# A change to a kernel

A Trainium2 kernel in raw Bass. Each change is traced through the code before it is run; then its result is given, and at the end why.

## The inputs

From the reference program:

~~~python
D_MODEL = 1024
BATCH = 1
SEQ = 256
DEPTH = 2
D_POOL = D_MODEL // 2
POOL_WINDOWS = (2, 4, 8, 16)
N_POOL_GROUPS = len(POOL_WINDOWS)
POOL_GROUP = D_POOL // N_POOL_GROUPS
D_ATTN = D_MODEL // 2
HEAD_DIM = 64
N_HEADS = D_ATTN // HEAD_DIM
DILATED_PATTERNS = ((128, 1), (512, 4), (2048, 16))
Q_BLOCK = 128
D_IN = D_POOL + 3 * D_ATTN
D_FF = 2816
N_EXPERTS = 8
TOP_K = 2
D_FF_EXPERT = 3584
EPS = 1e-6
N_DENSE = (DEPTH + 1) // 2
N_MOE = DEPTH // 2
D_MIX = D_MODEL
N_HEADS_A = 4
N_HEADS_B = 4
N_HEADS_C = D_MIX // HEAD_DIM - N_HEADS_A - N_HEADS_B
ROPE_DIM = HEAD_DIM // 4
ROPE_THETA = 500000.0
MOBA_BLOCK = 256
MOBA_TOPK = 3
DSA_TOPK = 256
IDX_HEADS = 8
IDX_DIM = 64
N_MOD = 9
RMS_EPS = 1e-6
NEG = -1e30
D_IN_2 = sum(SPLIT_SIZES)
_drawn_inputs = setup_inputs
def setup_inputs(seed=0):
    out = dict(first_inputs(seed))
    for name, value in second_inputs(seed + 1).items():
        if name != "x":
            out[name + "_2"] = value
    return out
def setup_inputs(seed=0):
    import zlib
    import numpy as np
    out = dict(_drawn_inputs(seed))
    spreads = {}
    factors = {'b_ada_2': 2.671, 'norm_g_2': 2.771, 'qk_g_2': 8.0, 'out_g_2': 4.263}
    for name, (base, spread) in spreads.items():
        noise = np.random.default_rng([zlib.crc32(name.encode()), seed]).standard_normal(out[name].shape)
        drawn = base * np.exp(spread * noise) if base else spread * noise
        out[name] = __import__('jax').numpy.asarray(drawn.astype(out[name].dtype))
    for name, factor in factors.items():
        out[name] = (out[name] * factor).astype(out[name].dtype)
    return out
~~~

## The kernel

This version passes the check below. Parts that the changes do not touch are left out, as marked.

~~~python
from contextlib import ExitStack
import concourse.bass as bass
import numpy as np
from concourse import mybir
P = 128
T = 256
D = 1024
KB = D // P
TT = T // P
D_FF = 2816
D_FFX = 3584
NE = 8
# ... lines 13 to 24 left out
CAP = 112
# ... lines 26 to 62 left out
for _n, _w in (("ident", P), ("headsel", KB * 16), ("spread", KB * P), ("rot", P), ("after", P),
               ("cmask0", P), ("cmask1", T),
               ("lmult0", P), ("lmult1", T), ("strict", T + P), ("cos", T), ("sin", T),
               ("invcnt", 4 * 16), ("iota", NE), ("slots", CAP)):
# ... lines 67 to 77 left out
def build(nc, x_in, wstream, astream, crow, wpool, wrouter, vectors, consts, out):
# ... lines 79 to 84 left out
    with ctx:
        def sb(name, shape, dtype=fp32):
            return ctx.enter_context(nc.sbuf_tensor(name, shape, dtype))
        def sem(name):
            return ctx.enter_context(nc.semaphore(name))
# ... lines 90 to 93 left out
        hT = sb("hT", [P, KB, T])
        cat = hT
        a_parts = sb("a_parts", [P, 2, KB, T], fp32r)
        a_hi, a_lo = a_parts[:, 0], a_parts[:, 1]
        sq = sb("sq", [P, KB, T])
# ... lines 99 to 102 left out
        vtok = sb("vtok", [P, TT, 1032])
        sm = sb("sm", [P, 4, T])
        st_l = [sq[:, 4 * i:4 * i + 3, :].rearrange("p k t -> p (k t)")[:, j * (T + P):(j + 1) * (T + P)]
                for i in range(2) for j in range(2)]
        sm2 = (sm, sq[:, 4:8, :])
        pT = sb("pT", [P, 4, TT, P])
# ... lines 109 to 112 left out
        select = (sb("select0", [P, P]), sq[:, 3, :])
# ... lines 114 to 117 left out
        hid_hi = sb("hid_hi", [P, 2, T], fp32r)
        hid_lo = sb("hid_lo", [P, 2, T], fp32r)
        ytok = proj[:, 0:2 * NE, :].rearrange("p (t j k) c -> p t j (k c)", t=TT, j=2)
# ... lines 121 to 126 stand in the diff
            "p (s n) -> p s n", s=ADA_SLOTS)
        silu_row = vtok[:, 0, 0:D]
        htok = vtok[:, :, 0:D]
        up_hi, up_lo = w_hi[:, :, 0:2 * D], w_lo[:, :, 0:2 * D]
        he_hi, he_lo = (w[:, :, 2 * D:3 * D].rearrange("p b (k c) -> p b k c", k=KB) for w in (w_hi, w_lo))
        ye = pT[:, :, :, :].rearrange("p a t c -> p (a t c)")
        wd_hi, wd_lo = (a.rearrange("p (b d) t -> p b (d t)", b=2) for a in (a_hi, a_lo))
        rt = sb("rt", [P, 12, TT, NE])
        wide = ctx.enter_context(nc.sbuf_tensor("wide", [P, 1], mybir.dt.int32))
        slot_of = ctx.enter_context(nc.sbuf_tensor("slot_of", [P, 2, TT], mybir.dt.int32))
        slot_rows = nc.dram_tensor("slot_rows", (NE * CAP, D), fp32).ap()
        slot_out = nc.dram_tensor("slot_out", (NE * CAP, D), fp32).ap()
# ... lines 139 to 148 left out
        wr = sb("wr", [P, KB, NE])
        def C(name):
            a, w = CONST[name]
            return cst[:, a:a + w]
# ... lines 153 to 155 left out
        ps = ctx.enter_context(nc.psum_tensor("ps", [P, 8, 512], fp32))
# ... lines 157 to 207 left out
        o_ready = sem("o_ready")
        o_copied = sem("o_copied")
        csq_ready = sem("csq_ready")
# ... lines 211 to 216 stand in the diff
        mask_ready = sem("mask_ready")
        pos_ready = sem("pos_ready")
        wide_ready = sem("wide_ready")
# ... lines 220 to 222 left out
        zero_outs = sem("zero_outs")
        slots_ready = sem("slots_ready")
        rows_out = sem("rows_out")
        rows_in = sem("rows_in")
        ye_out = sem("ye_out")
# ... lines 228 to 235 left out
        xg_ready = sem("xg_ready")
        xg_hi = sem("xg_hi")
        xg_lo = sem("xg_lo")
# ... lines 239 to 241 left out
        xdown_first = sem("xdown_first")
# ... lines 243 to 249 left out
        ye_ready = sem("ye_ready")
# ... lines 251 to 286 left out
        counts = {"dve": 0, "act": 0, "pool": 0}
        def after(engine, name, instruction):
            counts[name] += 1
            instruction.then_inc(chain[name], 1)
            engine.wait_ge(chain[name], counts[name])
        def gu_bank(c):
            return 4 + 2 * (c % 2)
        def chunks_before(f):
# ... lines 295 to 301 stand in the diff
            return lead, (n - 1 - lead) // NS
        def in_units(m):
            f, v = (IN1_F * FB, len(IN1_V) * TT) if m < 2 else (IN2_F * FB, len(IN2_V) * TT)
# ... lines 305 to 312 left out
        UNITS = []
        for tiles in IN_TILES:
            units = []
            for i, (kind, j) in enumerate(tiles):
                n = FB if kind == "f" else TT
# ... lines 318 to 321 left out
        def unit_tile(m, u):
            i, _, _, last = UNITS[m // 2][u]
# ... lines 324 to 363 left out
        def _(sp):
# ... lines 365 to 370 left out
            for dst, src in ((cst[:, :], consts), (wp[:, :, :], wpool), (wr[:, :, :], wrouter)):
# ... lines 372 to 388 left out
        def _(pool):
# ... lines 390 to 396 left out
            def norm(n):
                for i in range(3):
                    pool.wait_ge(sq_ready, KB * norm_at(n) + 2 * i + 2)
                    nc.gpsimd.tensor_tensor(sq[:, 2 * i, :], sq[:, 2 * i, :], sq[:, 2 * i + 1, :], ALU.add)\
# ... lines 401 to 414 left out
            def windows(m):
# ... lines 416 to 419 left out
                for i, step in enumerate((1, 2, 4, 8)):
                    dst = win[i % 2]
                    after(pool, "pool", nc.gpsimd.tensor_tensor(
                        dst[:, i:4, 16:16 + T], src[:, i:4, 16:16 + T],
                        src[:, i:4, 16 - step:16 - step + T], ALU.add))
                    after(pool, "pool", nc.gpsimd.tensor_scalar(
                        sq[:, i, 16:T], dst[:, i, 32:16 + T], 0.5 / step, None, ALU.mult))
                    after(pool, "pool", nc.gpsimd.tensor_tensor(
                        sq[:, i, 0:16], dst[:, i, 16:32], C("invcnt")[:, i * 16:(i + 1) * 16], ALU.mult))
                    src = dst
                nc.gpsimd.tensor_tensor(sq[:, 0:4, :], sq[:, 0:4, :], upad[:, :, 16:16 + T],
                                        ALU.subtract).then_inc(d_ready, 1)
            def ropes(m):
                n = len(PAIRS) * (m - 2)
                for i, (b, w) in enumerate(PAIRS):
                    pool.wait_ge(rot_ready, n + i + 1)
                    nc.gpsimd.tensor_tensor(proj[:, b:b + w, :], proj[:, b:b + w, :],
                                            C("cos").unsqueeze(1).broadcast_to([P, w, T]), ALU.mult)\
                        .then_inc(cos_ready, 1)
            def sticks(m):
                n = 8 * (m - 2)
                for h in range(10):
                    if h < 8:
                        pool.wait_ge(sp_ready, n + h + 1)
                        nc.gpsimd.tensor_tensor(st_d[:, h % 2, 2, :], st_d[:, h % 2, 0, :],
                                                C("strict"), ALU.mult).then_inc(spm_ready, 1)
                    if h > 1:
                        g = h - 2
                        pool.wait_ge(a_exp, n + g + 1)
                        nc.gpsimd.tensor_tensor(st_d[:, g % 2, 3, :], st_d[:, g % 2, 3, :],
                                                C("strict"), ALU.mult).then_inc(a_ready, 1)
            def zero_slots():
                nc.gpsimd.memset(zeros, 0.0).then_inc(zero_set, 1)
                pool.wait_ge(zero_set, 1)
                for e in range(1, NE):
                    pool.dma_start(slot_rows[e * CAP:(e + 1) * CAP, :], zeros[0:CAP, :]).then_inc(zero_rows, 16)
                pool.dma_start(slot_out[(NE - 1) * CAP:NE * CAP, :], zeros[0:CAP, :]).then_inc(zero_rows, 16)
            def zero_outputs():
                pool.wait_ge(zero_rows, 16 * NE)
                pool.dma_start(slot_out[0:(NE - 1) * CAP, :], slot_rows[CAP:NE * CAP, :]).then_inc(zero_outs, 16)
            def token_rows():
                pool.wait_ge(slots_ready, 2)
                pool.wait_ge(ht_copied, 4)
                pool.wait_ge(zero_outs, 16)
                for j in range(2):
                    for tt in range(TT):
                        nc.gpsimd.indirect_dma_start(
# ... lines 467 to 473 stand in the diff
                            ytok[:, tt, j, :], None, slot_out[:, :],
                            bass.IndirectOffsetOnAxis(ap=slot_of[:, j, tt:tt + 1], axis=0)).then_inc(rows_back, 16)
# ... lines 476 to 510 left out
        def _(act):
# ... lines 512 to 521 left out
            def inverse_root(dst, log, squares, eps, scale=1.0):
                after(act, "act", nc.scalar.activation(log, squares, ACT.Ln, scale=scale, bias=eps))
                return nc.scalar.activation(dst, log, ACT.Exp, scale=-0.5)
            def norm(n):
# ... lines 526 to 533 left out
                for k in range(KB):
                    if n:
                        act.wait_ge(x_ready, KB * (n - 1 - (n == 5)) + k + 1)
                    nc.scalar.activation(sq[:, k, :], xT[:, k, :], ACT.Square,
# ... lines 538 to 546 left out
                if n == 3:
                    act.wait_ge(both_squares, 1)
                    after(act, "act", nc.scalar.activation(both[:, KB:2 * KB], both[:, 0:KB], ACT.Ln))
# ... lines 550 to 556 left out
                if n < 3:
                    split_input(f"n{n}", hT, h_ready, KB * n)
                elif n >= 5:
                    for k in range(KB):
# ... lines 561 to 565 left out
                        nc.scalar.activation(a_hi[:, k, :], sq[:, k, :], ACT.Identity, bias=shift)\
                            .then_inc(ah_ready, 1)
                        if n == 5:
                            nc.scalar.activation(hT[:, k, :], xT[:, k, :], ACT.Square).then_inc(final_sq, 1)
# ... lines 570 to 708 left out
            def mixer1(m):
                in_copies(m, end=14)
                def between(i):
# ... lines 712 to 718 left out
                    if i == 1:
                        act.wait_ge(z_copied, 2 * (m + 1))
                        nc.scalar.activation(sq[:, 0:4, :], cat[:, 0:4, :], ACT.Square).then_inc(csq_ready, 1)
# ... lines 722 to 727 left out
            def mixer2(m):
                in_copies(m)
                for h in range(10):
                    n = 8 * (m - 2) + h
                    if h < 8:
# ... lines 733 to 737 left out
                        after(act, "act", nc.scalar.activation(term, z, ACT.Abs))
                        after(act, "act", nc.scalar.activation(term, term, ACT.Exp, scale=-1.0))
# ... lines 740 to 809 left out
            def down_hi(n, r):
                s, n_in = moe_tile(n)
                act.wait_ge(tile_in[s], r * (16 * FX // NS) + n_in)
                nc.scalar.activation(wd_hi[:, n % 2, :], ring[:, s, UP:TILE], ACT.Copy).then_inc(xdown_hi, 1)
            def moe_first():
                act.wait_ge(split_used, SPLITS[MOE_STAGE])
# ... lines 816 to 824 stand in the diff
                        c = e * FX + r * NS + j
                        act.wait_ge(gu_wide, c + 1)
                        act.wait_ge(hid_wide, c + 1)
                        nc.scalar.activation(sg[:, j % 2, :], ps[:, 4 + j % 2, 0:T], ACT.Silu)\
                            .then_inc(sg_wide, 1)
            def tokens(n_e, r, half, bank):
                act.wait_ge(xg_ready, r * 2 + (2 * n_e + half + 1))
                nc.scalar.activation(he_hi[:, n_e % 2, 4 * half:4 * half + 4, 0:CAP],
                                     ps[:, bank, 0:4 * CAP].rearrange("p (k c) -> p k c", k=4), ACT.Copy)\
                    .then_inc(xg_hi, 1)
            def moe_fast():
                def expert(n_e, r, last=False):
                    for c in range(FX):
# ... lines 838 to 840 left out
                        nc.scalar.activation(sg[0:CAP, n % 2, 0:P], ps[0:CAP, 4 + n % 2, 0:P], ACT.Silu)\
# ... lines 842 to 844 left out
                        if not (last and c == FX - 1):
                            act.wait_ge(xdown_done, r * FX + (n + 2))
                            down_hi(n + 1, r)
                        act.wait_ge(xturn_ready, r * FX + (n + 3))
                        nc.scalar.activation(hid_hi[:, n % 2, 0:CAP], ps[:, 6, 0:CAP], ACT.Copy)\
                            .then_inc(xhid_hi, 1)
                        if not (last and c >= FX - 2):
                            up_hi_half(n + 2, r, 1)
# ... lines 853 to 870 stand in the diff
                                tokens(n_e + 1, r, half, 7)
                        if n_e == 0 and c == TURN + 1:
                            act.wait_ge(gp_ready, 1)
                            nc.scalar.activation(scatter[0:CAP, :], ps[0:CAP, 7, 0:T], ACT.Copy).then_inc(gp_copied, 1)
                expert(0, 0)
                for n_e in range(1, NE - 1):
# ... lines 877 to 883 stand in the diff
            def moe():
                tokens(0, 0, 0, 6)
                tokens(0, 0, 1, 7)
                act.wait_ge(wide_ready, 1)
# ... lines 888 to 898 left out
            norm(3)
            moe_first()
            for i in range(4):
# ... lines 902 to 907 stand in the diff
            for l in range(2):
                norm(5 + 3 * l)
                ffn(2 + 2 * l, FF)
# ... lines 911 to 915 left out
        def _(dve):
# ... lines 917 to 924 left out
            def norm(n):
# ... lines 926 to 944 left out
                def scaled(k):
                    if n < 4:
                        g = V("norm_ffn" if n % 2 else "norm_mix", (n // 2) * KB + k)
                        nc.vector.scalar_tensor_tensor(hT[:, k, :], xT[:, k, :], g, norm_s[:, 1, :],
                                                       ALU.mult, ALU.mult).then_inc(h_ready, 1)
                    else:
                        by = both[:, 2 * KB + k:2 * KB + k + 1] if n == 5 else gs[:, n - 5, k:k + 1]
                        nc.vector.scalar_tensor_tensor(sq[:, k, :], xT[:, k, :], by, norm_s[:, 1, :],
                                                       ALU.mult, ALU.mult).then_inc(normed, 1)
                def rest(k):
                    dve.wait_ge(ah_ready, KB * e + k + 1)
                    if n >= 5:
                        dve.wait_ge(normed, KB * (n - 5) + k + 1)
                        at = s_at(k)
                        nc.vector.scalar_tensor_tensor(
                            a_lo[:, k, :], sq[:, k, :], mod[:, (n - 5) // 3, at:at + 1], a_hi[:, k, :],
                            ALU.add, ALU.subtract).then_inc(as_ready, 1)
                    else:
                        dve.wait_ge(h_ready, KB * n + k + 1)
                        nc.vector.tensor_tensor(a_lo[:, k, :], hT[:, k, :], a_hi[:, k, :],
# ... lines 965 to 1086 left out
            def mixer2(m):
# ... lines 1088 to 1180 left out
                def meanwhile(i):
# ... lines 1182 to 1184 left out
                    for tt in range(TT):
                        sc = select[tt][:, 0:P * (tt + 1)]
                        after(dve, "dve", nc.vector.tensor_scalar(sc, sc, 2 * NEG * 1e7, -NEG,
                                                                  ALU.is_le, ALU.mult))
                        after(dve, "dve", nc.vector.scalar_tensor_tensor(sc, sc, NEG, C(f"cmask{tt}"),
                                                                         ALU.add, ALU.add))
                softmax_units(m, [C("cmask0"), C("cmask1"), select[0][:, :], select[1]], meanwhile)
# ... lines 1192 to 1253 left out
            def both_norms():
                g = V("final", 0, KB)
                after(dve, "dve", nc.vector.tensor_tensor(both[:, 0:KB], g, g, ALU.mult))
                nc.vector.tensor_scalar(both[:, 0:KB], both[:, 0:KB], EPS, 1.0 / D, ALU.add, ALU.mult)\
                    .then_inc(both_squares, 1)
                after(dve, "dve", nc.vector.tensor_tensor(both[:, 2 * KB:3 * KB], gs[:, 0, :], g, ALU.mult))
                after(dve, "dve", nc.vector.tensor_scalar(both[:, 3 * KB:3 * KB + 1], V("eps"), EPS, None, ALU.mult))
# ... lines 1261 to 1267 left out
            def up_lo_half(n, r, half):
                s, _ = moe_tile(n)
                dve.wait_ge(xup_hi, r * (2 * FX) + (2 * n + half + 1))
                at = slice(half * D, (half + 1) * D)
                nc.vector.tensor_tensor(up_lo[:, n % 2, at], ring[:, s, at], up_hi[:, n % 2, at],
                                        ALU.subtract).then_inc(xup_lo, 1)
            def down_lo(n, r, signal):
                s, _ = moe_tile(n)
# ... lines 1276 to 1287 stand in the diff
                    nc.vector.tensor_tensor(
                        diag.rearrange("p (t c) -> p t c", t=TT),
                        C("ident").unsqueeze(1).broadcast_to([P, TT, P]),
                        rt[:, 3, :, bass.ds(e, 1)].broadcast_to([P, TT, P]), ALU.mult).then_inc(diag_wide, 1)
# ... lines 1292 to 1314 left out
            def tokens(n_e, r, half, bank):
                dve.wait_ge(xg_hi, r * 2 + (2 * n_e + half + 1))
                at = slice(4 * half, 4 * half + 4)
                nc.vector.tensor_tensor(he_lo[:, n_e % 2, at, 0:CAP],
                                        ps[:, bank, 0:4 * CAP].rearrange("p (k c) -> p k c", k=4),
                                        he_hi[:, n_e % 2, at, 0:CAP], ALU.subtract).then_inc(xg_lo, 1)
            def moe_fast():
                dve.wait_ge(xdown_first, 1)
                dve.sem_inc(tile_used, 1)
                def spot(e, tt):
                    nc.vector.tensor_scalar(gplace[:, tt, 0:CAP], C("slots"), rt[:, 1, tt, e:e + 1],
                                            rt[:, 3, tt, e:e + 1], ALU.is_equal, ALU.mult).then_inc(gplace_ready, 1)
                def mix(tt, j):
                    if j == 0:
                        dve.wait_ge(rows_back, 16 * 4)
                        nc.vector.tensor_scalar(ytok[:, tt, 0, :], ytok[:, tt, 0, :], rt[:, 9, tt, 0:1], None,
                                                ALU.mult).then_inc(scaled_row, 1)
                    else:
                        dve.wait_ge(scaled_row, tt + 1)
                        nc.vector.scalar_tensor_tensor(ytok[:, tt, 0, :], ytok[:, tt, 1, :], rt[:, 10, tt, 0:1],
# ... lines 1335 to 1341 left out
                def expert(n_e, r, last=False):
                    for c in range(FX):
# ... lines 1344 to 1346 left out
                        nc.vector.tensor_tensor(hid[0:CAP, n % 2, 0:P], sg[0:CAP, n % 2, 0:P], ps[0:CAP, 4 + n % 2, P:2 * P],
                                                ALU.mult).then_inc(xmul_ready, 1)
                        if not (last and c >= FX - 2):
                            up_lo_half(n + 2, r, 0)
                        if not (last and c == FX - 1):
                            down_lo(n + 1, r, tile_used)
                        dve.wait_ge(xhid_hi, r * FX + (n + 1))
                        nc.vector.tensor_tensor(hid_lo[:, n % 2, 0:CAP], ps[:, 6, 0:CAP], hid_hi[:, n % 2, 0:CAP],
                                                ALU.subtract).then_inc(xhid_lo, 1)
                        if not (last and c >= FX - 2):
                            up_lo_half(n + 2, r, 1)
                        for half in range(2):
                            if last and c == TURN_BACK[half] + 1:
# ... lines 1360 to 1367 stand in the diff
                for n_e in range(1, NE - 1):
                    expert(n_e, 0)
                expert(NE - 1, 0, last=True)
# ... lines 1371 to 1374 left out
                    dve.sem_inc(x_ready, KB // 2)
            def moe():
                dve.sem_inc(xmul_ready, 2)
# ... lines 1378 to 1391 stand in the diff
                d, e2, g1, g2 = (rt[:, i, :, 0:1] for i in (7, 8, 9, 10))
                idx = rt[:, 11, :, 0:1]
# ... lines 1394 to 1401 stand in the diff
                    after(dve, "dve", nc.vector.tensor_scalar(t0, t0, 1000.0, None, ALU.mult))
                    tt_(t0, t0, iota, ALU.add)
# ... lines 1404 to 1416 stand in the diff
                    t0, ps[:, 7, 0:TT * NE].rearrange("p (t e) -> p t e", t=TT)))
                for tt in range(TT):
                    nc.vector.tensor_scalar(place[:, tt, 0:CAP], C("slots"), rt[:, 1, tt, 0:1],
                                            rt[:, 0, tt, 0:1], ALU.is_equal, ALU.mult)\
                        .then_inc(place_ready, 1)
# ... lines 1422 to 1436 stand in the diff
                    tt_(own, onehot, t1, ALU.mult)
# ... lines 1438 to 1450 stand in the diff
                after(dve, "dve", nc.vector.tensor_tensor(mod_all[:, cols], mod_all[:, cols],
                                                          V("b_ada", g * ADA_PER, ADA_PER), ALU.add))
                for n in ((0,), (1, 2), (3,), (4, 5))[g]:
# ... lines 1454 to 1471 left out
            residual(1)
            norm(2)
            both_norms()
# ... lines 1475 to 1481 stand in the diff
                norm(5 + 3 * l)
                ffn(2 + 2 * l, FF)
                if l == 0:
# ... lines 1485 to 1493 left out
        def _(pe):
            mm = nc.tensor.matmul
            pe.wait_ge(x_loaded, 16 * 2)
            pe.wait_ge(const_set, 4)
            def mm3(o, stationary, moving, start, stop):
                mm(o, stationary[0], moving[0], start=start, stop=False, skip_group_check=True)
                mm(o, stationary[0], moving[1], start=False, stop=False, skip_group_check=True)
                return mm(o, stationary[1], moving[0], start=False, stop=stop, skip_group_check=True)
# ... lines 1502 to 1509 left out
            def norm(n):
                for i, k in enumerate((0, 2, 6, 4, 7)):
# ... lines 1512 to 1515 left out
                    ins = mm(SS[:, 0:T], ones[:, :], sq[:, k, :], start=i == 0, stop=i == 4)
                ins.then_inc(ss_ready, 1)
                if n in HEADS:
                    for _ in range(8):
                        mm(ps[:, 7, 0:T], ones[:, :], xT[:, 0, :] if n == 0 else C("cos"), start=True, stop=True)
            def final_sum():
                for k in range(KB):
                    pe.wait_ge(final_sq, k + 1)
                    ins = mm(ps[:, FINAL_BANK, 0:T], ones[:, :], hT[:, k, :], start=k == 0, stop=k == KB - 1)
# ... lines 1525 to 1530 left out
            def wait_h(n, k):
                pe.wait_ge(h_ready, KB * n + k + 1)
# ... lines 1533 to 1568 left out
            def early_scores(m, n):
# ... lines 1570 to 1575 left out
                if n == 14:
                    pe.wait_ge(d_ready, m + 1)
                    for g in range(4):
                        ins = mm(ps[:, 6 + g // 2, (g % 2) * T:(g % 2 + 1) * T], wp[:, 4 * m + g, :],
# ... lines 1580 to 1758 left out
            def mixer2(m, n):
# ... lines 1760 to 1764 left out
                def logits(h):
# ... lines 1766 to 1770 left out
                    mm(z[:, 0:T], proj[r:r + HD, 17 + b, 0:P], proj[r:r + HD, 13 + b, :],
                       start=True, stop=True)
                    mm(z[:, T:T + P], proj[r:r + HD, 17 + b, P:T], proj[r:r + HD, 13 + b, P:T],
                       start=True, stop=True).then_inc(zt_ready, 1)
                def weigh(h):
# ... lines 1776 to 1783 left out
                    mm(o[:, 0:T], vtok[:, 0, v0:v0 + HD], st_d[:, nn % 2, 3, 0:T], start=True, stop=False)
                    mm(o[:, P:T], vtok[:, 1, v0:v0 + HD], st_d[:, nn % 2, 3, T:T + P], start=False,
# ... lines 1786 to 1788 left out
                for h in range(10):
# ... lines 1790 to 1795 left out
                    if h < 8:
# ... lines 1797 to 1802 left out
                        mm(a[:, 0:T], C("after"), spm[:, 0:T], start=True, stop=False)
                        mm(a[:, P:T], ones[:, :], spm[:, T:T + P], start=False, stop=True)
                        mm(a[:, T:T + P], C("after"), spm[:, T:T + P], start=True, stop=True)\
# ... lines 1806 to 1810 left out
            def ffn(f, n, norm_n):
                base, stage = chunks_before(f), FFN_STAGE[f]
                q0 = SPLITS[stage]
                def up(c, r=0):
# ... lines 1815 to 1818 left out
                    for k, g in [(k, g) for k in range(KB) for g in range(2)] if c < 2 else \
# ... lines 1820 to 1829 left out
                        mm(ps[:, bank, :], hi, a_parts[:, :, k, :], start=k == 0, stop=k == KB - 1,
                           skip_group_check=True)
                        ins = mm(ps[:, bank, 0:T], lo, a_hi[:, k, :], start=False, stop=k == KB - 1,
# ... lines 1833 to 1855 left out
                    up(c)
                    down(c - 1)
                up(n - 1)
# ... lines 1859 to 1872 stand in the diff
                        ins = nc.tensor.transpose(ps[:, 4 + i % 2, j * P:(j + 1) * P],
                                                  hT[:, 4 * (i % 2) + j, (i // 2) * P:(i // 2 + 1) * P],
                                                  C("ident"))
                    ins.then_inc(ht_ready, 1)
                pe.wait_ge(mask_ready, 1)
                m0, m1 = rt[:, 0, 0, :], rt[:, 0, 1, :]
                before = C("strict")[:, 0:P]
                mm(ps[:, 7, 0:NE], before, m0, start=True, stop=True)
                mm(ps[:, 7, NE:2 * NE], before, m1, start=True, stop=False)
                mm(ps[:, 7, NE:2 * NE], ones[:, :], m0, start=False, stop=True)
                mm(ps[:, 7, 2 * NE:3 * NE], ones[:, :], m0, start=True, stop=False)
                mm(ps[:, 7, 2 * NE:3 * NE], ones[:, :], m1, start=False, stop=True).then_inc(pos_ready, 1)
                pe.wait_ge(ht_copied, 4)
            def moe_wide():
                t0 = STARTS[MOE_STAGE]
                def up(j, c, n_in):
# ... lines 1889 to 1892 left out
                    for g in range(2):
                        for k in range(KB):
                            ins = mm(ps[:, 4 + b, g * T:(g + 1) * T], w[:, k, g, :], hT[:, k, :],
                                     start=k == 0, stop=k == KB - 1)
                    ins.then_inc(gu_wide, 1)
                def down(j, c, first=False):
# ... lines 1899 to 1901 left out
                    for d in range(KB):
                        ins = mm(Y[:, d, :], w[:, d, :], hid[:, b, :], start=first and d % 2 == 0,
                                 stop=False, skip_group_check=True)
                    ins.then_inc(tile_used, 1)
                with nc.tensor.Fori(0, NE) as e:
                    pe.wait_ge(diag_wide, e + 1)
                    for tt in range(TT):
                        ins = mm(ps[:, 6, tt * P:(tt + 1) * P], ones[:, :], diag[:, tt * P:(tt + 1) * P],
# ... lines 1910 to 1924 left out
            def gather(half, bank):
                for k in range(4 * half, 4 * half + 4):
                    for tt in range(TT):
                        ins = mm(ps[:, bank, (k % 4) * CAP:(k % 4 + 1) * CAP], htok[:, tt, k * P:(k + 1) * P],
                                 place[:, tt, 0:CAP], start=tt == 0, stop=tt == TT - 1)
                ins.then_inc(xg_ready, 1)
            def moe_fast():
                def turn(n, r):
                    pe.wait_ge(xmul_ready, r * FX + (n + 3))
                    pe.wait_ge(xhid_lo, r * FX + (n + 2))
                    nc.tensor.transpose(ps[:, 6, 0:CAP], hid[0:CAP, n % 2, 0:P], C("ident")[0:CAP, 0:CAP]).then_inc(xturn_ready, 1)
                def up(n, r, first=False):
                    b, n_e = n % 2, n // FX
                    pe.wait_ge(xmul_ready, r * FX + (n + 1))
                    for k in range(KB):
                        if k % 4 == 0:
                            pe.wait_ge(xup_lo, r * (2 * FX) + (2 * n + k // 4 + 1))
                            if n % FX == 0:
                                pe.wait_ge(xg_lo, r * 2 + (2 * n_e + k // 4 + 1))
# ... lines 1944 to 1946 left out
                        ins = mm3(ps[0:CAP, 4 + b, 0:T], (he_hi[:, n_e % 2, k, 0:CAP], he_lo[:, n_e % 2, k, 0:CAP]),
                                  (up_hi[:, b, at], up_lo[:, b, at]), k == 0, k == KB - 1)
                    ins.then_inc(xup_done, 1)
                def down(n, r):
# ... lines 1951 to 1953 left out
                    for i, (h, w) in enumerate(((hid_hi, wd_hi), (hid_hi, wd_lo), (hid_lo, wd_hi))):
                        for half in range(2):
                            ins = mm(ps[0:CAP, bank + half, :], h[:, b, 0:CAP], w[:, b, half * D // 2:(half + 1) * D // 2],
                                     start=c == 0 and i == 0, stop=c == FX - 1 and i == 2, skip_group_check=True)
                    ins.then_inc(xdown_done, 1)
                def turn_rows(n_e, half):
                    for k in range(4 * half, 4 * half + 4):
                        ins = nc.tensor.transpose(ps[:, 7, (k % 4) * CAP:(k % 4 + 1) * CAP],
                                                  rows[0:CAP, k * P:(k + 1) * P], C("ident")[0:CAP, 0:CAP])
                    ins.then_inc(xg_ready, 1)
                def turn_back(half, bank):
                    for d in range(4 * half, 4 * half + 4):
                        for tt in range(TT):
                            at = (d % 2) * T + tt * P
                            ins = nc.tensor.transpose(ps[:, bank + d % 4 // 2, at:at + P],
                                                      ytok[:, tt, 0, d * P:(d + 1) * P], C("ident"))
                    ins.then_inc(ys_ready, 1)
                def scatter_half(half, bank):
                    for d in range(4 * half, 4 * half + 4):
                        ins = mm(ps[:, bank + d % 4 // 2, (d % 2) * T:(d % 2 + 1) * T], ye[0:CAP, d * P:(d + 1) * P],
                                 scatter[0:CAP, :], start=d % 2 == 0, stop=True, skip_group_check=True)
                    ins.then_inc(ys_ready, 1)
                def expert(n_e, r, last=False):
                    for c in range(FX):
# ... lines 1978 to 1982 left out
                        if n_e > 1 and c == 0:
                            pe.wait_ge(ye_ready, 2 * (n_e - 1))
                        down(n, r)
                        for half in range(2):
                            if last and c == TURN_BACK[half]:
                                pe.wait_ge(mixed_ready, TT)
                                pe.wait_ge(ye_ready, 2 * n_e)
                                if half:
                                    pe.wait_ge(ys_added, 2)
                                turn_back(half, 2 * ((n_e - 1) % 2))
                            if not last and c == GATHER[half]:
# ... lines 1994 to 2006 stand in the diff
                            ins.then_inc(gp_ready, 1)
                pe.sem_inc(xdown_done, 2)
# ... lines 2009 to 2014 left out
                pe.wait_ge(ye_ready, 2 * NE)
# ... lines 2016 to 2018 left out
            def moe():
                pe.wait_ge(place_ready, TT)
                gather(0, 6)
                pe.wait_ge(wide_ready, 1)
# ... lines 2023 to 2055 left out
def _constants():
# ... lines 2057 to 2062 left out
    put("ident", np.eye(P))
# ... lines 2064 to 2076 left out
    put("after", (i[:, None] > i[None, :]).astype(np.float32))
    for tt in range(TT):
# ... lines 2079 to 2095 left out
    put("invcnt", np.broadcast_to(np.concatenate([1.0 / np.minimum(t[:16] + 1, w) for w in (2, 4, 8, 16)]),
                                  (P, 4 * 16)))
    put("iota", np.broadcast_to(np.arange(NE), (P, NE)))
    put("slots", np.broadcast_to(np.arange(CAP), (P, CAP)))
# ... lines 2100 to 2155 left out
~~~

## The check

Each version is built for the chip and then run in the instruction-level simulator with its race detector on. The run must end, and the outputs must be finite and agree with the reference within bounds. A version can fail by a data race, a semaphore race, a deadlock, NaN or inf, wrong values, a read of memory that it has not written, or a refusal by the build. The simulator fills memory that was never written with NaN and refuses most reads of bytes that still belong to an earlier tile. The race detector takes semaphore waits and drains, with what follows from them, as order. Queue order serves between TensorE's matmuls and transposes, except in the row-tile case below; on another engine it does not order a compute instruction's write after an earlier compute instruction's read, whatever the distance. It also counts as data races, when nothing orders them, two engines on one PSUM bank and 32-partition quadrant, reads included; two matmuls from different row tiles of one tiling mode into one bank and quadrant; and two Pool instructions in which different Q7 cores both read or both write the same 16 partitions, the cores being counted from each operand's start partition. A wait on an engine's compute instruction covers its earlier compute instructions. Most reads of SBUF or PSUM bytes last written under another tensor's name are refused, padding included.

## Change 1, to the kernel above

~~~diff
--- before.py
+++ after.py
@@ -121,6 +121,7 @@
         diag, gate = proj[:, 2 * NE, :], proj[:, 2 * NE + 1, :]
         place, gplace = (sq[:, i, :].rearrange("p (t c) -> p t c", t=TT) for i in range(2))
         scatter = sq[:, 2, :]
+        logit_row = sq[0:NE, 3, :]
         rows = sq[:, 4:8, :].rearrange("p k t -> p (k t)")
         zeros = sm[:, :, :].rearrange("p k t -> p (k t)")
         ada_w = proj[:, 0:ADA_SLOTS * D // T, :].rearrange("p k t -> p (k t)").rearrange(
@@ -211,6 +212,8 @@
         css_ready = sem("css_ready")
         cat_root = sem("cat_root")
         cat_ready = sem("cat_ready")
+        logit_rows = sem("logit_rows")
+        logit_copied = sem("logit_copied")
         logit_ready = sem("logit_ready")
         route_exp_in = sem("route_exp_in")
         route_exp = sem("route_exp")
@@ -295,7 +298,10 @@
             return f * FF - (FF if f > 1 else 0)
         def moe_tile(n):
             return (STARTS[MOE_STAGE] + n) % NS, 16 * ((STARTS[MOE_STAGE] + n) // NS + 1)
-        GATHER, MIX, TURN_BACK, TURN = (8, 11), 8, (14, 17), 14
+        GATHER, MIX, TURN_BACK, TURN = (20, 23), 14, (20, 23), 14
+        PIECE = 16
+        PIECES = CAP // PIECE
+        ALL_IN = 16 * PIECES
         UP = 2 * KB * P
         def ffn_loop(n):
             lead = 2 + (n - 3) % NS
@@ -467,7 +473,7 @@
                             slot_rows[:, :], bass.IndirectOffsetOnAxis(ap=slot_of[:, j, tt:tt + 1], axis=0),
                             htok[:, tt, :], None).then_inc(rows_out, 16)
                 pool.wait_ge(rows_out, 16 * 4)
-                pool.wait_ge(ye_out, 16 * (NE - 1))
+                pool.wait_ge(ye_out, ALL_IN * (NE - 1))
                 for tt in range(TT):
                     for j in range(2):
                         nc.gpsimd.indirect_dma_start(
@@ -816,9 +822,8 @@
                 for n in range(2):
                     for half in range(2):
                         up_hi_half(n, 0, half)
-                down_hi(0, 0)
             def moe_wide():
-                for _ in range(NE - 1):
+                for _ in range(PIECES * (NE - 1)):
                     act.sem_inc(ye_out, 16)
                 with nc.scalar.Fori(0, NE) as e, nc.scalar.Fori(0, FX // NS) as r:
                     for j in range(NS):
@@ -853,18 +858,24 @@
                         if n_e and c < 2:
                             act.wait_ge(xdown_done, r * FX + (n_e * FX + 2))
                             if n_e > 1 and c == 0:
-                                act.wait_ge(ye_out, 16 * (n_e - 1))
+                                act.wait_ge(ye_out, ALL_IN * (n_e - 1))
                             nc.scalar.activation(ye[0:CAP, c * 512:(c + 1) * 512],
                                                  ps[0:CAP, 2 * ((n_e - 1) % 2) + c, :], ACT.Copy).then_inc(ye_ready, 1)
-                        if n_e and c == 2:
-                            act.wait_ge(ye_ready, 2 * n_e)
-                            act.wait_ge(zero_outs, 16)
-                            act.dma_start(slot_out[(n_e - 1) * CAP:n_e * CAP, :], ye[0:CAP, :]).then_inc(ye_out, 16)
-                        if not last and c == 3:
-                            act.wait_ge(rows_out, 16 * 4)
-                            if n_e:
-                                act.wait_ge(xg_ready, 2 * n_e + 2)
-                            act.dma_start(rows[0:CAP, :], slot_rows[(n_e + 1) * CAP:(n_e + 2) * CAP, :])\
+                        if n_e and 2 <= c < 2 + PIECES:
+                            if c == 2:
+                                act.wait_ge(ye_ready, 2 * n_e)
+                                act.wait_ge(zero_outs, 16)
+                            a = PIECE * (c - 2)
+                            act.dma_start(slot_out[(n_e - 1) * CAP + a:(n_e - 1) * CAP + a + PIECE, :],
+                                          ye[a:a + PIECE, :]).then_inc(ye_out, 16)
+                        if not last and 10 <= c < 10 + PIECES:
+                            if c == 10:
+                                act.wait_ge(rows_out, 16 * 4)
+                                if n_e:
+                                    act.wait_ge(xg_ready, 2 * n_e + 2)
+                            a = PIECE * (c - 10)
+                            act.dma_start(rows[a:a + PIECE, :],
+                                          slot_rows[(n_e + 1) * CAP + a:(n_e + 1) * CAP + a + PIECE, :])\
                                 .then_inc(rows_in, 16)
                         for half in range(2):
                             if not last and c == GATHER[half] + 1:
@@ -877,7 +888,7 @@
                     expert(n_e, 0)
                 expert(NE - 1, 0, last=True)
                 act.wait_ge(xdown_done, NE * FX + 2)
-                act.wait_ge(ye_out, 16 * (NE - 1))
+                act.wait_ge(ye_out, ALL_IN * (NE - 1))
                 for c in range(2):
                     nc.scalar.activation(ye[0:CAP, c * 512:(c + 1) * 512], ps[0:CAP, 2 * ((NE - 1) % 2) + c, :], ACT.Copy)\
                         .then_inc(ye_ready, 1)
@@ -902,6 +913,7 @@
                 act.wait_ge(ht_ready, i + 1)
                 nc.scalar.activation(htok[:, i // 2, (i % 2) * 512:(i % 2 + 1) * 512], ps[:, 4 + i % 2, :],
                                      ACT.Copy).then_inc(ht_copied, 1)
+            down_hi(0, 0)
             act.wait_ge(route_exp_in, 1)
             nc.scalar.activation(rt[:, 8, :, 0:1], rt[:, 7, :, 0:1], ACT.Exp).then_inc(route_exp, 1)
             moe()
@@ -1276,12 +1288,9 @@
                 dve.wait_ge(xdown_hi, r * FX + (n + 1))
                 nc.vector.tensor_tensor(wd_lo[:, n % 2, :], ring[:, s, UP:TILE], wd_hi[:, n % 2, :],
                                         ALU.subtract).then_inc(signal, 1)
-            def moe_first():
-                for n in range(2):
-                    for half in range(2):
-                        up_lo_half(n, 0, half)
-                down_lo(0, 0, xdown_first)
             def moe_wide():
+                slots()
+                gates()
                 dve.sem_inc(hid_wide, 2)
                 dve.sem_inc(y_added, 1)
                 with nc.vector.Fori(0, NE) as e:
@@ -1360,8 +1369,12 @@
                                 add(0, half, 2 * ((n_e - 1) % 2))
                             if not last and c == GATHER[half] + 1:
                                 tokens(n_e + 1, r, half, 7)
-                        if n_e == 0 and 2 <= c < 2 + TT:
-                            spot(NE - 1, c - 2)
+                        if n_e == 0 and c == 1:
+                            slots()
+                        if n_e == 0 and c == 4:
+                            gates()
+                        if n_e == 0 and 6 <= c < 6 + TT:
+                            spot(NE - 1, c - 6)
                         if last and MIX <= c < MIX + 2 * TT:
                             mix(*divmod(c - MIX, 2))
                 expert(0, 0)
@@ -1378,14 +1391,18 @@
                 dve.sem_inc(xhid_lo, 2)
                 dve.sem_inc(ys_added, 1)
                 tokens(0, 0, 0, 6)
+                up_lo_half(1, 0, 1)
                 tokens(0, 0, 1, 7)
-                gates()
+                down_lo(0, 0, xdown_first)
                 is_wide = nc.vector.value_load(wide[0:1, 0:1], min_val=0, max_val=1)
                 with nc.vector.If(is_wide == 0):
                     moe_fast()
                 with nc.vector.Else():
                     moe_wide()
             def router():
+                dve.wait_ge(logit_rows, 1)
+                nc.vector.tensor_copy(logit_row, ps[0:NE, 6, 0:T]).then_inc(logit_copied, 1)
+                up_lo_half(0, 0, 0)
                 dve.wait_ge(logit_ready, 1)
                 lg, t0, t1, oh1, oh2 = (rt[:, i, :, :] for i in range(5))
                 m1, m2 = rt[:, 5, :, 0:1], rt[:, 6, :, 0:1]
@@ -1394,8 +1411,6 @@
                 iota = C("iota").unsqueeze(1).broadcast_to([P, TT, NE])
                 def bc(a):
                     return a.broadcast_to([P, TT, NE])
-                def tt_(o, a, b, op):
-                    after(dve, "dve", nc.vector.tensor_tensor(o, a, b, op))
                 def first_max(mx, onehot):
                     after(dve, "dve", nc.vector.tensor_reduce(mx, lg, AX, ALU.max))
                     tt_(t0, lg, bc(mx), ALU.is_lt)
@@ -1404,13 +1419,14 @@
                     after(dve, "dve", nc.vector.tensor_reduce(idx, t0, AX, ALU.min))
                     tt_(onehot, iota, bc(idx), ALU.is_equal)
                 after(dve, "dve", nc.vector.tensor_copy(
-                    lg, ps[:, 6, 0:TT * NE].rearrange("p (t e) -> p t e", t=TT)))
+                    lg, ps[:, 6, T:T + TT * NE].rearrange("p (t e) -> p t e", t=TT)))
                 first_max(m1, oh1)
                 after(dve, "dve", nc.vector.tensor_scalar(t1, oh1, TAKEN, None, ALU.mult))
                 tt_(lg, lg, t1, ALU.add)
                 first_max(m2, oh2)
                 nc.vector.tensor_tensor(lg, oh1, oh2, ALU.add).then_inc(mask_ready, 1)
                 nc.vector.tensor_tensor(d, m2, m1, ALU.subtract).then_inc(route_exp_in, 1)
+                up_lo_half(0, 0, 1)
                 dve.wait_ge(mask_ready, 1)
                 dve.wait_ge(pos_ready, 1)
                 after(dve, "dve", nc.vector.tensor_copy(
@@ -1422,15 +1438,13 @@
                 after(dve, "dve", nc.vector.tensor_reduce(m1[:, 0, :], ps[:, 7, TT * NE:(TT + 1) * NE], AX, ALU.max))
                 nc.vector.tensor_scalar(wide[:, :], m1[:, 0, :], CAP + 0.5, None, ALU.is_gt)\
                     .then_inc(wide_ready, 1)
-            def gates():
+                up_lo_half(1, 0, 0)
+                dve.wait_ge(wide_ready, 1)
+            def tt_(o, a, b, op):
+                after(dve, "dve", nc.vector.tensor_tensor(o, a, b, op))
+            def slots():
                 t0, t1, oh1, oh2, own = (rt[:, i, :, :] for i in (1, 2, 3, 4, 6))
-                e2, g1, g2, idx = (rt[:, i, :, 0:1] for i in (8, 9, 10, 11))
                 iota = C("iota").unsqueeze(1).broadcast_to([P, TT, NE])
-                def bc(a):
-                    return a.broadcast_to([P, TT, NE])
-                def tt_(o, a, b, op):
-                    after(dve, "dve", nc.vector.tensor_tensor(o, a, b, op))
-                dve.wait_ge(route_exp, 1)
                 after(dve, "dve", nc.vector.tensor_scalar(t1, t0, CAP - 1.0, None, ALU.min))
                 after(dve, "dve", nc.vector.scalar_tensor_tensor(t1, iota, float(CAP), t1, ALU.mult, ALU.add))
                 for j, onehot in enumerate((oh1, oh2)):
@@ -1438,13 +1452,19 @@
                     after(dve, "dve", nc.vector.tensor_reduce(rt[:, 5, :, 1 + j:2 + j], own, AX, ALU.add))
                     nc.vector.tensor_scalar(slot_of[:, j, :].unsqueeze(2), rt[:, 5, :, 1 + j:2 + j], 0.0, None, ALU.add)\
                         .then_inc(slots_ready, 1)
+            def gates():
+                oh1, oh2 = (rt[:, i, :, :] for i in (3, 4))
+                e2, g1, g2, idx = (rt[:, i, :, 0:1] for i in (8, 9, 10, 11))
+                def bc(a):
+                    return a.broadcast_to([P, TT, NE])
+                dve.wait_ge(slots_ready, 2)
+                dve.wait_ge(route_exp, 1)
                 after(dve, "dve", nc.vector.tensor_scalar(idx, e2, 1.0, None, ALU.add))
                 after(dve, "dve", nc.vector.reciprocal(g1, idx))
                 tt_(g2, e2, g1, ALU.mult)
                 tt_(oh1, oh1, bc(g1), ALU.mult)
                 tt_(oh2, oh2, bc(g2), ALU.mult)
                 tt_(oh1, oh1, oh2, ALU.add)
-                dve.wait_ge(wide_ready, 1)
             def modulation(g):
                 cols = slice(g * ADA_PER, (g + 1) * ADA_PER)
                 dve.wait_ge(ada_used, (g + 1) * ADA_PER)
@@ -1475,7 +1495,6 @@
             mixer1(1)
             residual(2)
             norm(3)
-            moe_first()
             router()
             moe()
             for l in range(2):
@@ -1859,14 +1878,17 @@
                 down(n - 2)
                 down(n - 1)
             def router():
-                for tt in range(TT):
-                    for k in range(KB):
-                        if tt == 0:
-                            wait_h(3, k)
-                        ins = mm(ps[:, 6, tt * NE:(tt + 1) * NE], hT[:, k, tt * P:(tt + 1) * P],
-                                 wr[:, k, :], start=k == 0, stop=k == KB - 1)
-                ins.then_inc(logit_ready, 1)
+                for k in range(KB):
+                    wait_h(3, k)
+                    ins = mm(ps[0:NE, 6, 0:T], wr[:, k, :], hT[:, k, :], start=k == 0, stop=k == KB - 1)
+                ins.then_inc(logit_rows, 1)
                 for i in range(4):
+                    if i == 2:
+                        pe.wait_ge(logit_copied, 1)
+                        for tt in range(TT):
+                            ins = nc.tensor.transpose(ps[:, 6, T + tt * NE:T + (tt + 1) * NE],
+                                                      logit_row[:, tt * P:(tt + 1) * P], C("ident")[0:NE, 0:NE])
+                        ins.then_inc(logit_ready, 1)
                     if i >= 2:
                         pe.wait_ge(ht_copied, i - 1)
                     for j in range(4):
@@ -1994,13 +2016,13 @@
                                 if half:
                                     pe.wait_ge(xg_lo, r * 2 + (2 * n_e + 3))
                                 else:
-                                    pe.wait_ge(rows_in, 16 * (n_e + 1))
-                                    if n_e == 1:
+                                    pe.wait_ge(rows_in, ALL_IN * (n_e + 1))
+                                    if n_e == 0:
                                         pe.wait_ge(gp_copied, 1)
                                 turn_rows(n_e + 1, half)
                         if n_e == 0 and c == TURN:
                             pe.wait_ge(gplace_ready, TT)
-                            pe.wait_ge(xg_lo, 4)
+                            pe.wait_ge(xg_lo, 2)
                             for tt in range(TT):
                                 ins = nc.tensor.transpose(ps[0:CAP, 7, tt * P:(tt + 1) * P],
                                                           gplace[:, tt, 0:CAP], C("ident"))
~~~

### Trace

1. The diff in order.
- `logit_row = sq[0:NE, 3, :]`: a new view of `sq`.
- Semaphores `logit_rows` and `logit_copied`.
- GATHER (20,23), MIX 14, TURN_BACK (20,23), TURN 14; PIECE 16, PIECES 7, ALL_IN 112.
- Pool: the `ye_out` wait becomes 112*7.
- ACT: `down_hi(0, 0)` moves after the `htok` copies; wide increments of `ye_out` go from 7 to 49; `slot_out` and `rows` transfers are cut into 7 pieces of 16 partitions.
- DVE: `moe_first` is dissolved into `router` and `moe`; `gates` is split into `slots` and `gates`, called inside `moe_fast` and `moe_wide`; `tt_` is hoisted.
- PE: logits come out as [8,256] in bank 6, are copied to `logit_row`, then transposed to bank 6 columns 256..271; `rows_in`, `gp_copied` and `xg_lo` waits change.

2. `logit_row`: who writes it before PE reads? DVE copies `ps[0:NE, 6, 0:T]` after `logit_rows`; PE waits `logit_copied` before the transposes. The old content of `sq[:, 3]` was last read by Pool in norm(3)'s pair sums. Those feed the sum, the root and then `h_ready`, for which the logits wait. The names do not collide with `place`, `gplace`, `scatter` (0, 1, 2) or `rows` (4..7). Closed.

3. Bank 6. PE's transposes at i == 2 come after `logit_copied`, so DVE's read is over. DVE reads columns 256..271 after `logit_ready`. PE's next write to bank 6 is `gather(0, 6)`, behind `place_ready`, which DVE raises after that read. Operands: stationary [128,8], moving [128,256], out [8,256]; transpose in [8,128] with an 8x8 identity, out [128,8]. The transposes overwrite and clear flags only, not data, by the PSUM page of the Trainium skill. Legal.

4. Does the router deadlock? PE at i == 2 needs DVE's copy, which needs only `logit_rows`. DVE's `up_lo_half(0, 0, 0)` needs `xup_hi` 1, which ACT gives in `moe_first` before its `ht_ready` waits. The low halves run in order (0,0), (0,1), (1,0), (1,1), so `xup_lo` reaches 1..4 as PE expects. `down_lo(0, 0, xdown_first)` needs `xdown_hi` 1, issued by ACT after the `htok` copies and before `moe()`. No cycle.

5. Pieces. `ye_out`: at expert 2, c == 0, ACT waits 112; exactly 7 DMAs of 16 have been issued. At expert 7 it waits 112*6 with six sets issued; Pool's 784 is all seven sets. Each wait is a full total, so the Trainium skill's warning on DMAs sharing a semaphore (DMA page) does not bite. The wide branch gives 49*16 = 784. `rows_in` is 112*(n_e+1), again full totals: 112 at expert 0, 784 at expert 6. Rows 0..111 are covered by a = 0..96. The first piece's waits stand on ACT's queue ahead of the others.

6. Is `rows` reused too early? At c == 10 ACT waits `xg_ready` 2*n_e+2: two from `gather` plus two per expert from `turn_rows`, so expert n_e's turns are done. Closed.

7. Bank 7. Expert 0, c = 14: PE transposes `gplace` after `xg_lo` 2, that is after `tokens(0,0,1,7)` on DVE, itself behind ACT's `xg_hi`. ACT copies at c = 15; PE at c = 20 waits `gp_copied`, then `turn_rows(1, 0)`; c = 23 waits `xg_lo` 3. At expert 1, c = 20, the earlier `up` of expert 1 already waited for `xg_lo` 4. `spot` at c = 6, 7 precedes c = 14. Closed.

8. Last expert: ACT issues `ye` pieces at c = 2..8; Pool gathers after 784; DVE mixes at c = 14..17; PE turns back at 20 and 23, with the adds at 21 and 24. `ye_ready` 14 frees banks 0 and 1. No cycle.

9. Data of `slots` and `gates`: `slots` reads `rt` 1, 3, 4 and writes 2, 5, 6; every step chains. `gates` waits `slots_ready` 2 and `route_exp` 1, then rewrites 3 and 4. `place` used `rt` 0 and 1, untouched. `spot` reads `rt` 3 after the chained last step. Expert 0 calls them at c = 1 and c = 4, before ACT's `rows_out` wait at c = 10. Data order holds.

10. What does `after` do inside a runtime branch? Its body is `counts[name] += 1`, `instruction.then_inc(chain[name], 1)`, `engine.wait_ge(chain[name], counts[name])`. The count is a Python number advanced while the code is built; the semaphore advances only where the instruction runs. `slots` holds 2 + 2*2 = 6 `after` steps (the `slot_of` writes use `slots_ready`), and `gates` holds 6. Both sit in `with nc.vector.If(is_wide == 0): moe_fast()` and again in `with nc.vector.Else(): moe_wide()`.

Let the count be N before the If. The fast branch is built with waits N+1..N+12. The Else is built next with waits N+13..N+24, and building ends at N+24. At run time only one branch executes, adding 12.

11. Fast taken: inside, N+1..N+12 are met. After the branch the chain stands at N+12 while the next `after(dve, "dve", ...)` waits for N+25 and gets N+13. That wait can never be met. Wide taken: the first step of `slots` waits for N+13 with the chain at N+1, and DVE stops at once.

12. Could something restore the count? The printed If/Else has nothing between the branches, and the diff adds no increment of `chain["dve"]`. Before the change `gates()` ran ahead of the If, and the printed DVE branch code (`spot`, `mix`) uses own semaphores (`gplace_ready`, `scaled_row`). The ends of `moe_fast` and `moe_wide` are left out; a compensation there is not visible.

13. Is there a later DVE `after`? After `moe()` DVE runs norm(5), ffn and the second program's layers. `mixer2(m)` on DVE indexes m - 2, so it serves the second program, which follows the first program's MoE. Its `meanwhile` holds `after(dve, "dve", nc.vector.tensor_scalar(sc, sc, 2 * NEG * 1e7, ...))`. The call itself is in left-out lines, but the second program's attention must run there. So the fast path hangs in mixer2 at the latest, perhaps sooner.

14. Forecast: the logits' new path, the pieces and the new turns hold. The single fault is the build-time count advanced by both branches, 12 too many on either path. It stops DVE on every schedule: in the Else at once, or after the If at the next chained step. A hang is expected; the remaining doubt is a compensation in left-out lines.

Verdict before the run: it deadlocks (chance of passing: 10 in 100).

### Result

The version deadlocked.

~~~text
DeadlockException: Deadlock detected!
simulate(): machine quiescent with 64 timeline(s) still parked — deadlock:
  core 0 I-10267: parked on SemWait { wait: SyncWait { sync_type: semaphore, id: 235, ant_name: Some("chain_dve"), wait_mode: sem_ge_imm, wait_value: Some(54), wait_reg: None }, receive_overhead_ns: 7 }
  core 0 I-25846: parked on SemWait { wait: SyncWait { sync_type: semaphore, id: 131, ant_name: Some("pair_ready"), wait_mode: sem_ge_imm, wait_value: Some(16), wait_reg: None }, receive_overhead_ns: 29 }
[cut]
~~~

## Trying a fix

Steps 10 and 11 found it: `counts["dve"]` grows by 24 at build, `chain_dve` by 12 at run. The first line's I-10267 awaits 54 on that semaphore, likely past the If or in the Else; the second's `pair_ready` 16 is likely downstream. Both branches must start from one count.

~~~diff
--- before.py
+++ after.py
@@ -1396,7 +1396,9 @@
                 down_lo(0, 0, xdown_first)
                 is_wide = nc.vector.value_load(wide[0:1, 0:1], min_val=0, max_val=1)
+                chained = counts["dve"]
                 with nc.vector.If(is_wide == 0):
                     moe_fast()
                 with nc.vector.Else():
+                    counts["dve"] = chained
                     moe_wide()
             def router():
~~~

Each branch is now built with waits N+1 to N+12 and leaves the Python count at N+12, which equals the semaphore after whichever branch runs. No wait is removed. The risk is a chained step in the left-out lines of one branch only, which would unbalance the ends, or a race that the deadlock hid in the new pieces and PSUM order. The printed orders hold, so a pass is likely. Chance of passing: 85 in 100.

The patched version passed the check.

The run confirms that with `counts["dve"] = chained` the executed branch and what follows it complete; the patched version was not run on a chip. It cures the fault: no wait is dropped, no order is added, and no overlap or part of the change is given up. One execution takes one arm, and no message names it, so the other arm rests on the arithmetic.

## Why change 1 failed

The rule comes from the code: `after` counts while the kernel is built, and its semaphore rises only where the instruction runs. A runtime branch whose arms share such a count, with no compensation by further increments, therefore needs arms that start from the same count and leave the same count. Before the change `gates()` ran once, ahead of the If, and the printed DVE steps of both arms used semaphores of their own. The semaphore arithmetic does not depend on the simulator, so a chip would wait for ever too (not run).

The trace in hindsight. The forecast of a deadlock was right, and steps 10 and 11 decided it; their counts hold. Step 9's "every step chains" is loose: the two `slot_of` writes raise `slots_ready` instead, as step 10 says. Step 12 left open a compensation in left-out lines; the deadlock, and the pass of the patched version, speak against one on the path that ran. Step 13 rested on left-out lines for a later chained DVE step, and the `m - 2` it gives to DVE's `mixer2` is printed only for Pool's `ropes` and `sticks` and ACT's `mixer2`; the step is needed only if the fast branch ran, and the message does not name the branch.

To carry over. When a change moves instructions that use a build-time semaphore count into one or both arms of a runtime If/Else, check that each arm is built from the count that the semaphore has on entry, and that whichever arm runs leaves the semaphore at the count from which the code after it is built.
